# A change to a kernel

A Trainium2 kernel in raw Bass. Each change is traced through the code before it is run; then its result is given, and at the end why.

## The inputs

From the reference program:

~~~python
D_MODEL = 2048
BATCH = 1
SEQ = 256
DEPTH = 1
GRID_W = 64
CTX_LEN = 256
EPS = 1e-6
MLA_HEADS = 8
MLA_NOPE = 128
MLA_ROPE = 64
MLA_V = 128
MLA_Q_RANK = 512
MLA_KV_RANK = 512
MLA_SCALE = (MLA_NOPE + MLA_ROPE) ** -0.5
ROPE_BASE = 10000.0
NA_HEADS = 4
NA_HEAD_DIM = 128
NA_KH = 8
NA_KW = 16
NA_SCALE = NA_HEAD_DIM ** -0.5
FN_GROUPS = 4
FN_CH = 128
MLA_WIDTH = MLA_HEADS * MLA_V
NA_WIDTH = NA_HEADS * NA_HEAD_DIM
FN_WIDTH = FN_GROUPS * FN_CH
MIX_WIDTH = MLA_WIDTH + NA_WIDTH + FN_WIDTH
IN_SPLITS = (MLA_Q_RANK, MLA_KV_RANK, MLA_ROPE, NA_WIDTH, NA_WIDTH, NA_WIDTH, FN_WIDTH)
IN_COLS = sum(IN_SPLITS)
D_FF = 5632
CONV_W = 3
Q_BLOCK = 128
HEAD_DIM = 64
A_Q_HEADS = 16
A_KV_HEADS = 4
A_GROUP = A_Q_HEADS // A_KV_HEADS
WINDOW = 128
B_HEADS = 16
BLOCK = 128
D_FF_2 = ((8 * D_MODEL // 3 + 255) // 256) * 256
A_Q_W = A_Q_HEADS * HEAD_DIM
A_KV_W = A_KV_HEADS * HEAD_DIM
B_W = B_HEADS * HEAD_DIM
IN_WIDTH = sum(IN_SPLITS_2)
_drawn_inputs = setup_inputs
def setup_inputs(seed=0):
    out = dict(first_inputs(seed))
    for name, value in second_inputs(seed + 1).items():
        if name != "x":
            out[name + "_2"] = value
    return out
def setup_inputs(seed=0):
    import zlib
    import numpy as np
    out = dict(_drawn_inputs(seed))
    spreads = {}
    factors = {'g_attn': 7.577,
     'g_ffn': 3.292,
     'g_q': 8.0,
     'g_kv': 8.0,
     'na_rpb': 8.0,
     'conv_b': 4.058,
     'norm_mix_g_2': 5.144,
     'sink_logits_2': 17.777,
     'norm_ffn_g_2': 4.065,
     'norm_final_g_2': 7.653}
    for name, (base, spread) in spreads.items():
        noise = np.random.default_rng([zlib.crc32(name.encode()), seed]).standard_normal(out[name].shape)
        drawn = base * np.exp(spread * noise) if base else spread * noise
        out[name] = __import__('jax').numpy.asarray(drawn.astype(out[name].dtype))
    for name, factor in factors.items():
        out[name] = (out[name] * factor).astype(out[name].dtype)
    return out
~~~

## The kernel

This version passes the check below. Parts that the changes do not touch are left out, as marked.

~~~python
from contextlib import ExitStack
import numpy as np
import concourse.bass as bass
from concourse import mybir
F32 = mybir.dt.float32
F32R = mybir.dt.float32r
ALU = mybir.AluOpType
ACT = mybir.ActivationFunctionType
AX_X = mybir.AxisListType.X
P = 128
D = 2048
T = 256
KT = D // P
FF = 5632
FT = FF // P
R = 4
RR = 6
LEAD = R
LAG = 2
CH = 1024
GW = 512
CPG = KT // 2
EPS = 1e-6
BIG = 1e30
MLA_H, NOPE, ROPE, VD, RANK = 8, 128, 64, 128, 512
RT = RANK // P
MLA_SCALE = (NOPE + ROPE) ** -0.5
NA_H, NA_ROWS, GRID_W, NA_KH, NA_KW = 4, 4, 64, 8, 16
# ... lines 29 to 44 left out
CHUNKS = []
# ... lines 46 to 58 left out
N_CHUNKS = len(CHUNKS)
AT = {q: c for c, q in enumerate(CHUNKS)}
BASE = {s: AT[(s, 0)] for s in dict.fromkeys(q[0] for q in CHUNKS)}
# ... lines 62 to 79 left out
SEQ = []
for _c in range(N_CHUNKS):
    SEQ.append(("weights", _c))
    for _ in range(EXTRA.get(_c, 0)):
        SEQ.append(("extra", sum(q[0] == "extra" for q in SEQ)))
POS = {q: i for i, q in enumerate(SEQ)}
FIRST_EXTRA = {}
_n = 0
for _c in range(N_CHUNKS):
    FIRST_EXTRA[_c] = _n
    _n += EXTRA.get(_c, 0)
OUT_K = [0, 1, 2, 3, 6, 7, 4, 5]
TURN = 2 * CPG
SUMS = {}
N_SUMS = 0
for _s, _n in (("out", 8), ("up", 88), ("down", 16), ("qa", 8), ("kva", 2), ("qkb", 16),
# ... lines 96 to 101 stand in the diff
for _s, _n in (("kva", 2), ("vb", 4)):
    ROWS[_s] = N_ROWS
    N_ROWS += _n
NORM = {}
_t = 0
for _i, (_s, _n) in enumerate((("ffn", KT), ("fin", KT), ("mix2", KT), ("ffn2", KT), ("fin2", KT))):
    NORM[_s] = (_t, 0, _i, _n)
    _t += 0 if _s == "fin" else _n
def host_tables():
# ... lines 111 to 143 left out
    tri = (k >= q).astype(f)
    stick = np.concatenate([strict, np.zeros((P, P), f), strict, tri], axis=1)
    qi, ki = np.arange(P)[:, None], np.arange(2 * P)[None, :]
    dist = P + qi - ki
# ... lines 148 to 154 stand in the diff
            return ctx.enter_context(nc.semaphore(name))
        top = [-(-nc.sbuf_base // 32) * 32]
        def place(name, shape, dt=F32, at=None):
            size = 4 * int(np.prod(shape[1:]))
            if at is None:
                at = top[0]
                top[0] += -(-size // 32) * 32
            assert at + size <= nc.sbuf_usable_end, (name, at + size - nc.sbuf_usable_end)
            return nc.alloc_sbuf_tensor_at(name, shape, dt, offset=at), at
        K1 = 1024
        raw, _ = place("raw", [P, RR, CH])
        hi, _ = place("hi", [P, R, CH], F32R)
        lo, _ = place("lo", [P, R, CH], F32R)
        x, home = place("x", [P, KT, T])
        tmp, tmp_at = place("tmp", [P, 4, T])
        base, _ = place("base", [P, 2 * P + 2])
        ident, ones, pick = base[:, 0:P], base[:, P:2 * P], base[0:4, 2 * P:2 * P + 2]
        vecs, _ = place("vecs", [P, NV])
        cvec, _ = place("cvec", [P, 2, KT])
        csil, _ = place("csil", [P, KT, 2])
        csplit, _ = place("csplit", [P, KT, 4], F32R)
        mrows, _ = place("mrows", [P, 2, 2 * P])
        first_mod, _ = place("first_mod", [P, KT, 4])
        first_gain, _ = place("first_gain", [P, KT, 2])
        late_part, _ = place("late_part", [P, 4 * KT, 2])
        late, _ = place("late", [P, 4 * KT])
        ffn_gain, _ = place("ffn_gain", [P, KT])
        mask, _ = place("mask", [P, GRID_W])
        std, _ = place("std", [P, T])
        rinv, _ = place("rinv", [P, 2, T])
        small, _ = place("small", [P, 8 * 24])
# ... lines 186 to 188 left out
        pair, both_at = place("pair", [P, KT, 2, T], F32R)
        reg = top[0]
        assert reg + 96 * K1 <= nc.sbuf_usable_end, reg + 96 * K1 - nc.sbuf_usable_end
        both, _ = place("both", [P, KT, 2, 2, T], F32R, both_at)
        holes, _ = place("holes", [P, 2 * KT, 2, T], F32, both_at)
        xc, _ = place("xc", [P, KT, 2, T], at=reg + 32 * K1)
        kn, _ = place("kn", [P, NA_H, 2, T], at=reg + 32 * K1)
        vn, _ = place("vn", [P, 4, GW], at=reg + 40 * K1)
        cqn, _ = place("cqn", [P, RT, 2, T], F32R, reg + 48 * K1)
        qn, _ = place("qn", [P, NA_H, T], at=reg + 48 * K1)
        f_sb, _ = place("f_sb", [P, 2, GW], at=reg + 52 * K1)
        bias, _ = place("bias", [P, NA_H, 2, T], at=reg + 56 * K1)
        ckvn, _ = place("ckvn", [P, RT, 2, 2 * T], F32R, reg + 64 * K1)
        prob, _ = place("prob", [P, 2, 2, 2 * T], at=reg + 64 * K1)
        probT, _ = place("probT", [P, 2, 4, T], at=reg + 72 * K1)
        c_bc, _ = place("c_bc", [P, D], at=reg + 80 * K1)
        qnope, _ = place("qnope", [P, MLA_H, T], at=home)
        qrope, _ = place("qrope", [P, MLA_H // 2, T], at=home + 8 * K1)
        kre, _ = place("kre", [P, 2, T], at=home + 12 * K1)
        kro, _ = place("kro", [P, 2, T], at=home + 14 * K1)
        dft, _ = place("dft", [P, 4 * T + 2 * P], at=reg)
        wfn, _ = place("wfn", [P, FN_G, P], at=reg + 5 * K1)
        uv, _ = place("uv", [P, FN_G, 2 * T], at=reg + 7 * K1)
        spec, _ = place("spec", [P, FN_G, T], at=reg + 15 * K1)
        hid, _ = place("hid", [P, FT, 2, T], F32R, reg)
        sq_acc, _ = place("sq_acc", [P, 2, 2, T], at=reg + 88 * K1)
        sq_slot, _ = place("sq_slot", [P, 2, 2, T], at=reg + 92 * K1)
        gate, _ = place("gate", [P, 4, T], at=reg + 88 * K1)
        val, _ = place("val", [P, 4, T], at=reg + 92 * K1)
        qa, _ = place("qa", [P, PAIRS, T], at=reg)
        ka, _ = place("ka", [P, 2, T], at=reg + 8 * K1)
        va, _ = place("va", [P, 2, A_KV * HD], at=reg + 10 * K1)
        qkb, _ = place("qkb", [P, 2 * PAIRS, T], at=reg + 12 * K1)
        vb, _ = place("vb", [P, 2, B_H * HD], at=reg + 28 * K1)
        gates, _ = place("gates", [P, 2 * KT, T], at=reg + 36 * K1)
        W3 = 3 * P
        sa, _ = place("sa", [P, 2, 2, W3], at=reg + 68 * K1)
        saT, _ = place("saT", [P, 2, 2, W3], at=reg + 74 * K1)
        sp_, _ = place("sp_", [P, 2, 2, W3], at=reg + 80 * K1)
        zb, _ = place("zb", [P, 3, 2, W3], at=reg + 86 * K1)
# ... lines 229 to 234 stand in the diff
            o = VEC[name][0] + i
            return vecs[:, o:o + n]
        def half(bank, i):
            return ps[:, bank, i * T:(i + 1) * T]
# ... lines 239 to 247 left out
        x_again, stored = sem("x_again"), sem("stored")
        hi_ready, lo_ready, weights_used, extra_used = sem("hi_ready"), sem("lo_ready"), sem("weights_used"), sem("extra_used")
# ... lines 250 to 271 left out
        sums_ready, rows_copied, resid = sem("sums_ready"), sem("rows_copied"), sem("resid")
        sq_piece, sq_added, sq_sum, mix_ms, x_between = (sem("sq_piece"), sem("sq_added"), sem("sq_sum"), sem("mix_ms"),
                                                         sem("x_between"))
        std_ready, rinv_ready, scaled, norm_hi, norm_lo = (sem("std_ready"), sem("rinv_ready"), sem("scaled"),
# ... lines 276 to 280 left out
        m_hi, m_lo = sem("m_hi"), sem("m_lo")
        sw_scores, sw_biased, sw_max, sw_neg = sem("sw_scores"), sem("sw_biased"), sem("sw_max"), sem("sw_neg")
        sw_exps, sw_sum, sw_probs, sw_flip, sw_flipc = (sem("sw_exps"), sem("sw_sum"), sem("sw_probs"),
                                                       sem("sw_flip"), sem("sw_flipc"))
        sb_z, sb_zb, sb_ln, sb_sp, sb_suffix, sb_d, sb_a = (sem("sb_z"), sem("sb_zb"), sem("sb_ln"), sem("sb_sp"),
# ... lines 286 to 291 stand in the diff
        def split_view(part, c, k, n):
            return part[:, c % R, 0:k * n].rearrange("p (k n) -> p k n", k=k)
        def split_hi(e, a, b):
            for c in range(a, min(b, N_CHUNKS)):
                p = POS[("weights", c)]
                e.wait_ge(landed[p % RR], 16 * (p // RR + 1))
                if c >= R:
                    e.wait_ge(weights_used, c - R + 1)
                if CHUNKS[c][0] == "kr":
                    src = raw_of(p)[:, 0:CH // 2].rearrange("p (k n) -> p k n", n=ROPE)
                    dst = hi[:, c % R, :].rearrange("p (k j n) -> p k j n", j=2, n=ROPE)
                    e.activation(dst[:, :, 0], src, ACT.Copy)
                    e.activation(dst[:, :, 1], src, ACT.Copy).then_inc(hi_ready, 1)
                else:
                    e.activation(hi[:, c % R, :], raw_of(p), ACT.Copy).then_inc(hi_ready, 1)
        def split_lo(e, a, b):
            for c in range(a, min(b, N_CHUNKS)):
                p = POS[("weights", c)]
                e.wait_ge(hi_ready, c + 1)
                if CHUNKS[c][0] == "kr":
                    src = raw_of(p)[:, 0:CH // 2].rearrange("p (k n) -> p k n", n=ROPE)
                    dst = lo[:, c % R, :].rearrange("p (k j n) -> p k j n", j=2, n=ROPE)
                    top_ = hi[:, c % R, :].rearrange("p (k j n) -> p k j n", j=2, n=ROPE)
                    e.tensor_tensor(dst[:, :, 0], src, top_[:, :, 0].bitcast(F32), ALU.subtract)
                    e.tensor_tensor(dst[:, :, 1], src, top_[:, :, 1].bitcast(F32), ALU.subtract).then_inc(lo_ready, 1)
                else:
                    e.tensor_tensor(lo[:, c % R, :], raw_of(p), hi[:, c % R, :].bitcast(F32), ALU.subtract)\
                        .then_inc(lo_ready, 1)
                for i in range(FIRST_EXTRA[c], FIRST_EXTRA[c] + EXTRA.get(c, 0)):
                    late_dot(e, i)
        def late_dot(e, i):
# ... lines 323 to 326 left out
            e.tensor_tensor_reduce(out=raw_of(p), in0=raw_of(p), in1=c_bc[:, (i % 2) * CH:(i % 2 + 1) * CH], scale=1.0,
                                   scalar=0.0, op0=ALU.mult, op1=ALU.add,
                                   accum_out=late_part[:, i // 2, i % 2:i % 2 + 1]).then_inc(extra_used, 1)
        def late_bias(e, which):
            a, b = {"gt1": (0, KT), "second": (KT, 3 * KT), "gt2": (3 * KT, 4 * KT)}[which]
            n = {"gt1": 1, "second": 2, "gt2": 3}[which]
            e.wait_ge(extra_used, LATE_BY[which])
            e.tensor_tensor(late[:, a:b], late_part[:, a:b, 0], late_part[:, a:b, 1], ALU.add).then_inc(late_sum, 1)
# ... lines 335 to 342 stand in the diff
                    kt = ch * kpc + k
                    if need is not None:
                        need(kt)
                    last = jobs(kt, split_view(hi, c, kpc, w)[:, k], split_view(lo, c, kpc, w)[:, k],
                                kt == 0, kt == n_chunks * kpc - 1)
                last.then_inc(weights_used, 1)
        def features(e, bank, whi, wlo, act, first, last):
            out = ps[:, bank, :]
            both_ = act.rearrange("p s t -> p (s t)")
            if first:
                e.matmul(out, whi, both_, start=True, stop=False)
                return e.matmul(out[:, T:2 * T], wlo, act[:, 0, :], start=False, stop=False)
            e.matmul(out[:, T:2 * T], wlo, act[:, 0, :], start=False, stop=False)
            return e.matmul(out, whi, both_, start=False, stop=last)
        def three(e, out, whi, wlo, ahi, alo, first, last):
            e.matmul(out, whi, ahi, start=first, stop=False, skip_group_check=True)
            e.matmul(out, whi, alo, start=False, stop=False, skip_group_check=True)
            return e.matmul(out, wlo, ahi, start=False, stop=last, skip_group_check=True)
        def tokens(e, out, whi, wlo, ahi, alo, first, last):
            e.matmul(out, alo, whi, start=first, stop=False)
            e.matmul(out, ahi, wlo, start=False, stop=False)
# ... lines 364 to 369 stand in the diff
            e.dma_start(base[:], base_tab).then_inc(s_base, 16)
            def load(p):
                if p >= RR:
                    kind, i = SEQ[p - RR]
                    if kind == "weights":
                        e.wait_ge(lo_ready, i + 1)
# ... lines 376 to 386 left out
                load(4 + i)
            for p in range(8, 24):
                load(p)
            e.dma_start(c_bc[:], c_bc_d).then_inc(s_cbc, 16)
# ... lines 391 to 401 stand in the diff
        def square(e, n, src, scale=None):
            if n >= 2:
                e.wait_ge(sq_added, n - 1)
            if scale is None:
                e.activation(sq_slot[:, n % 2], src, ACT.Square).then_inc(sq_piece, 1)
            else:
                e.activation(sq_slot[:, n % 2, 0], src[:, 0], ACT.Square, scale=scale[:, 0:1])
                e.activation(sq_slot[:, n % 2, 1], src[:, 1], ACT.Square, scale=scale[:, 1:2]).then_inc(sq_piece, 1)
        def add_square(e, n, acc, first, apart=1):
            e.wait_ge(sq_piece, n + 1)
            if first:
                e.tensor_copy(acc, sq_slot[:, n % 2]).then_inc(sq_added, 1)
            else:
                e.wait_ge(sq_added, n + 1 - apart)
                e.tensor_tensor(acc, acc, sq_slot[:, n % 2], ALU.add).then_inc(sq_added, 1)
        def sum_squares(e, n, acc, bank):
            e.wait_ge(sq_added, n)
            for k in range(2):
                m = e.matmul(ps[:, bank, 0:T], ones, acc[:, k, :], start=(k == 0), stop=(k == 1))
            m.then_inc(sq_sum, 1)
        def root(e, name):
            idx, n = NORM[name][2], NORM[name][3]
            e.wait_ge(sq_sum, N_SUM[name])
            if idx >= 1:
                e.wait_ge(rinv_ready, idx)
            e.activation(std[:], ps[:, STAT[name], 0:T], ACT.Sqrt, bias=vec("eps"), scale=1.0 / (n * P))\
                .then_inc(std_ready, 1)
        def inv_rms(e, name, slot=0):
            idx = NORM[name][2]
            e.wait_ge(std_ready, idx + 1)
            e.reciprocal(rinv[:, slot, :], std[:]).then_inc(rinv_ready, 1)
            e.wait_ge(rinv_ready, idx + 1)
        def norm_scale(e, name, t, src, g, slot=0, out=None):
            if out is None:
                out = tmp[:, t % 4, :]
            e.scalar_tensor_tensor(out=out, in0=src, scalar=g, in1=rinv[:, slot, :], op0=ALU.mult, op1=ALU.mult)\
                .then_inc(scaled, 1)
# ... lines 439 to 477 left out
        RES = {"out": 0, "down": 16, "out2": 32, "down2": 48}
# ... lines 479 to 496 left out
        def _(e):
# ... lines 498 to 507 left out
            def first_hi(kt):
# ... lines 509 to 511 left out
                for v in range(2):
                    e.activation(t[:, v, :], t[:, v, :], ACT.Identity, bias=first_mod[:, kt, 2 + v:3 + v],
                                 scale=first_gain[:, kt, v:v + 1]).then_inc(xc_mod, 1)
# ... lines 515 to 559 left out
            for m in range(RT):
# ... lines 561 to 564 left out
                dst = sq_acc[:, 1] if m == 0 else sq_slot[:, (m - 1) % 2]
# ... lines 566 to 585 left out
            e.activation(rinv[:].rearrange("p s t -> p (s t)"), ps[:, 0, :], ACT.Sqrt, bias=vec("eps"),
                         scale=1.0 / RANK).then_inc(c_std, 1)
# ... lines 588 to 594 left out
            for r in range(NA_ROWS):
                a0 = NA_KH - 1 - r
                src = rpb[:, :, a0:a0 + NA_ROWS, :].rearrange("w h a c -> w h (a c)")
# ... lines 598 to 600 left out
            for gg in range(2):
                e.wait_ge(weights_used, BASE["ukv"] + 2 * (gg + 1))
                e.wait_ge(c_rinv, 3)
                for tt in range(4):
                    bk = ((1, 2, 3, 4), (5, 6, 7, 0))[gg][tt]
                    e.activation(holes[:, 4 * tt + 2 * gg:4 * tt + 2 * gg + 2, 1, :], by_two(ps[:, bk, :]), ACT.Copy,
                                 scale=small[:, 160 + tt:161 + tt]).then_inc(v_copied, 1)
# ... lines 608 to 610 left out
            for n in range(N + 2):
                h, t = n // 2, n % 2
                if n < N:
# ... lines 614 to 616 left out
                    src = ps[:, 3 + n % 3, :] if h < MLA_H else prob[:, h % 2, t, :]
                    e.activation(prob[:, h % 2, t, :], src, ACT.Exp, bias=small[:, 24 + n:25 + n],
                                 scale=MLA_SCALE if h < MLA_H else 1.0,
# ... lines 620 to 669 left out
            def onto_x(at, stage, size, squares_of):
                b = BASE[stage]
                end = b + 4 * size + LEAD
                e.preload_act_table_set("sqrt_and_others")
                for g in range(4):
                    to = min(b + (g + 1) * size + LEAD + CPG, end - 1)
                    split_hi(e, at, to)
                    at = max(at, to)
                    squares_of(g)
                split_hi(e, end - 1, end)
            def resid_squares(stage, n):
                def squares_of(g):
                    for i in range(2):
                        e.wait_ge(resid, RES[stage] + 4 * g + 2 * i + 2)
                        square(e, n + 2 * g + i, x[:, 4 * g + 2 * i:4 * g + 2 * i + 2, :])
                return squares_of
# ... lines 686 to 695 left out
            def ffn(s_up, s_down, n_ffn, conv):
                def turn(j):
                    b = BASE[s_up] + TURN * j
                    u = SUMS[s_up] + 8 * j
                    def centre_tap(group_, buf, m):
                        f = FT * group_ + m + 4 * j
                        e.activation(buf[:, m, :], tmp[:, m, :], ACT.Identity, bias=vec("conv_b", f),
                                     scale=vec("conv_w", 2 * FT + f)).then_inc(centre, 1)
                    def hidden(m):
# ... lines 705 to 759 left out
            for i in range(PAIRS + 2):
# ... lines 761 to 766 left out
                if i < PAIRS:
                    e.wait_ge(sw_neg, 2 * (i + 1))
                    e.activation(small[:, 128:132], small[:, 132:136], ACT.Exp).then_inc(sw_exps, 1)
                    for h in range(2):
                        for b_ in range(2):
                            q = slice(0, P) if b_ == 0 else slice(P, W3)
                            k = 2 * h + b_
                            e.activation(sa[:, i % 2, h, q], sa[:, i % 2, h, q], ACT.Exp,
                                         bias=small[:, 136 + k:137 + k],
                                         accum_out=small[:, 140 + k:141 + k]).then_inc(sw_exps, 1)
                hi_of(2)
                if i < PAIRS:
# ... lines 779 to 783 left out
                    e.activation(lnb[:], lnb[:], ACT.Exp, scale=-1.0).then_inc(sb_step, 1)
                    e.wait_ge(sb_step, 2 * i + 2)
                    e.activation(lnb[:], lnb[:], ACT.Ln, bias=1.0).then_inc(sb_ln, 1)
                hi_of(3)
                if 1 <= i <= PAIRS:
# ... lines 789 to 792 left out
                    e.activation(saT[:, n % 2], ps[:, 4:6, 0:W3], ACT.Copy).then_inc(sw_flipc, 1)
# ... lines 794 to 806 left out
                if i < PAIRS:
                    e.wait_ge(weights_used, BASE["gates"] + (i + 1) * CPG)
                    for q in range(2):
                        e.activation(gates[:, 4 * i + 2 * q:4 * i + 2 * q + 2, :].rearrange("p a t -> p (a t)"),
                                     ps[:, 2 * (i % 2) + q, :], ACT.Copy).then_inc(gates_raw, 1)
                for t in O2_AT.get(i, ()):
                    e.wait_ge(o2_raw, 2 * (t % 4) + 2)
                    e.activation(pair[:, 2 * t:2 * t + 2, 0, :], qkb[:, 2 * t:2 * t + 2, :], ACT.Copy).then_inc(o2_hi, 1)
# ... lines 815 to 818 left out
            for g in range(4):
                b = BASE["bra"] + g * 4 + LEAD
                open_gates(g)
                split_hi(e, b, b + 4)
            for g in range(4):
                b = BASE["brb"] + g * 4 + LEAD
                open_gates(4 + g)
                split_hi(e, b, b + 4)
                for m in range(4):
                    t = 4 * g + m
                    e.wait_ge(merged, t + 1)
                    e.activation(pair2[:, t, 0, :], gates[:, t, :], ACT.Copy).then_inc(m_hi, 1)
            onto_x(BASE["out2"] + LEAD, "out2", CPG, resid_squares("out2", SQ["ffn2"]))
# ... lines 832 to 839 stand in the diff
            e.tensor_tensor(csplit[:, :, 2:4], csil[:], csplit[:, :, 0:2].bitcast(F32), ALU.subtract)\
                .then_inc(csplit_lo, 1)
            split_lo(e, 0, 4)
            def modulation(kt):
                e.wait_ge(mod_turned, kt + 1)
                e.tensor_tensor(first_mod[:, kt], ps[:, 7, 0:4], vec("b_first", 4 * kt, 4), ALU.add).then_inc(mod_ready, 1)
                e.wait_ge(mod_ready, kt + 1)
                e.scalar_tensor_tensor(out=first_gain[:, kt], in0=first_mod[:, kt, 0:2], scalar=1.0,
                                       in1=vec("g_attn", kt).to_broadcast([P, 2]), op0=ALU.add, op1=ALU.mult)\
# ... lines 849 to 853 left out
            for i in range(4):
                split_lo(e, 4 + i, 5 + i)
                for kt in range(4 * i, 4 * i + 4):
                    e.wait_ge(sqx_piece, kt + 1)
                    if kt == 0:
                        e.tensor_copy(sq_acc[:, 0], sq_slot[:, 0]).then_inc(sqx_added, 1)
                    else:
                        e.wait_ge(sqx_added, kt)
                        e.tensor_tensor(sq_acc[:, 0], sq_acc[:, 0], sq_slot[:, kt % 2], ALU.add).then_inc(sqx_added, 1)
# ... lines 863 to 867 left out
            e.reciprocal(rinv[:], rinv[:]).then_inc(rinvx, 1)
# ... lines 869 to 885 left out
            for m in range(RT):
                e.wait_ge(cq_hi, m + 1 if m % 2 else m + 2)
                e.scalar_tensor_tensor(out=cqn[:, m, 1, :], in0=half(m // 2, m % 2), scalar=vec("g_q", m),
                                       in1=cqn[:, m, 0, :].bitcast(F32), op0=ALU.mult, op1=ALU.subtract).then_inc(cq_lo, 1)
# ... lines 890 to 914 left out
            for g in range(6):
                if g < 4:
                    e.wait_ge(weights_used, BASE["uqn"] + g + 1)
                    dst = qnope[:, 2 * g:2 * g + 2, :]
                else:
                    e.wait_ge(weights_used, BASE["uqr"] + 2)
                    dst = qrope[:, 2 * (g - 4):2 * (g - 4) + 2, :]
# ... lines 922 to 945 left out
            for n in range(N + 2):
                h, t = n // 2, n % 2
                if n < N:
# ... lines 949 to 964 left out
                    e.tensor_scalar(small[:, 24 + n:25 + n], small[:, n:n + 1],
                                    -(MLA_SCALE if h < MLA_H else 1.0), None, ALU.mult).then_inc(negmax, 1)
# ... lines 967 to 980 left out
                if n < N:
                    e.wait_ge(exps, n + 1)
                    e.reciprocal(small[:, 72 + n:73 + n], small[:, 48 + n:49 + n]).then_inc(recips, 1)
                    e.wait_ge(recips, n + 1)
                    pb = prob[:, h % 2, t, :]
                    e.tensor_scalar(pb, pb, small[:, 72 + n:73 + n], None, ALU.mult).then_inc(probs, 1)
# ... lines 987 to 1004 left out
            def sum_out(bank, out):
                e.tensor_reduce(out, ps[:, bank, :].rearrange("p (s t) -> p t s", s=2), AX_X, ALU.add)\
                    .then_inc(sums_ready, 1)
            def add_onto_x(t, src, gt):
                g = 1.0 if gt is None else late[:, gt + t:gt + t + 1]
                e.scalar_tensor_tensor(out=x[:, t, :], in0=src, scalar=g, in1=x[:, t, :], op0=ALU.mult, op1=ALU.add)\
                    .then_inc(resid, 1)
            def residual(stage, n, t, m, gt):
                e.wait_ge(sums_ready, SUMS[stage] + n + 1)
                add_onto_x(t, tmp[:, m, :], gt)
            def squared(name):
                def add(g):
# ... lines 1017 to 1025 stand in the diff
                    e.wait_ge(weights_used, b + (g + 1) * size)
                    for m in range(4):
                        if g:
                            e.wait_ge(resid, RES[stage] + 4 * (g - 1) + m + 1)
                        sum_out(4 * (g % 2) + m, tmp[:, m, :])
                        if m:
                            residual(stage, 4 * g + m - 1, 4 * g + m - 1, m - 1, gt)
                        split_lo(e, at, min(at + 2, end - 1))
# ... lines 1034 to 1040 stand in the diff
                split_lo(e, at, to)
                at = max(at, to)
                e.wait_ge(weights_used, b + (g + 1) * CPG)
                if g == 0:
                    e.wait_ge(x_again, 16)
                for m in range(4):
                    if g in (0, 3):
                        add_onto_x(4 * g + m, half((1 if g == 0 else 3) + m // 2, m % 2), GT1)
                    else:
                        if g == 2:
                            e.wait_ge(resid, 4 + m + 1)
                        sum_out(((3, 4, 5, 6), (7, 0, 1, 2))[g - 1][m], tmp[:, m, :])
# ... lines 1053 to 1059 left out
                if g == 2:
                    late_bias(e, "second")
                    e.scalar_tensor_tensor(out=ffn_gain[:], in0=late[:, SC2:SC2 + KT], scalar=1.0,
                                           in1=vec("g_ffn", 0, KT), op0=ALU.add, op1=ALU.mult).then_inc(late_gain, 1)
# ... lines 1064 to 1068 left out
            def ffn(s_up, s_down, n_ffn, conv, gt, then):
                def turn(j):
                    b = BASE[s_up] + TURN * j
                    u = SUMS[s_up] + 8 * j
                    def taps(group_, buf, m):
                        f = FT * group_ + m + 4 * j
                        e.wait_ge(centre, 4 * group_ + m + 1 + 8 * j)
                        e.scalar_tensor_tensor(out=buf[:, m, 1:T], in0=tmp[:, m, 0:T - 1], scalar=vec("conv_w", f),
                                               in1=buf[:, m, 1:T], op0=ALU.mult, op1=ALU.add).then_inc(sides, 1)
# ... lines 1078 to 1081 left out
                    def product(m):
# ... lines 1083 to 1086 left out
                        else:
                            e.wait_ge(sums_ready, u + 4 + m + 1)
                        e.tensor_tensor(val[:, m, :], val[:, m, :] if conv else tmp[:, m, :], gate[:, m, :],
                                        ALU.mult).then_inc(prod, 1)
                    def hidden_low(m):
                        e.wait_ge(hid_hi, 44 * n_ffn + m + 1 + 4 * j)
# ... lines 1093 to 1095 left out
                    e.wait_ge(weights_used, b + CPG)
# ... lines 1097 to 1105 left out
                    e.wait_ge(weights_used, b + 2 * CPG)
                    for m in range(4):
                        if not conv:
                            e.wait_ge(silu_done, 44 * n_ffn + m + 1 + 4 * j)
                        sum_out(4 + m, tmp[:, m, :])
# ... lines 1111 to 1114 left out
                        c = b + LEAD + 2 * CPG + 2 * m
                        split_lo(e, c, c + 2)
                    product(3)
                    for m in (1, 2, 3):
                        hidden_low(m)
                for j in range(11):
# ... lines 1121 to 1127 stand in the diff
            ffn("up", "down", 0, True, GT2, squared_twice)
            inv_rms(e, "fin")
            e.tensor_tensor(rinv[:, 1, :], rinv[:, 0, :], rinv[:, 0, :], ALU.mult).then_inc(mix_ms, 1)
            e.wait_ge(mix_ms, 1)
            e.wait_ge(sq_sum, 3)
            e.scalar_tensor_tensor(out=rinv[:, 1, :], in0=ps[:, STAT["mix2"], 0:T], scalar=1.0 / D, in1=rinv[:, 1, :],
                                   op0=ALU.mult, op1=ALU.mult).then_inc(mix_ms, 1)
            def block1_out(t):
                e.scalar_tensor_tensor(out=x[:, t, :], in0=x[:, t, :], scalar=vec("g_final", t), in1=rinv[:, 0, :],
                                       op0=ALU.mult, op1=ALU.mult).then_inc(x_between, 1)
# ... lines 1138 to 1151 left out
            for g in range(2):
# ... lines 1153 to 1155 left out
                e.wait_ge(weights_used, BASE["qa"] + (g + 1) * CPG)
# ... lines 1157 to 1162 left out
            e.wait_ge(weights_used, BASE["kva"] + CPG)
# ... lines 1164 to 1166 left out
            for g in range(4):
                split_lo(e, b + LEAD + g * CPG, b + LEAD + (g + 1) * CPG)
                e.wait_ge(weights_used, b + (g + 1) * CPG)
# ... lines 1170 to 1176 left out
            for i in range(PAIRS + 2):
# ... lines 1178 to 1213 left out
                if i < PAIRS:
# ... lines 1215 to 1219 left out
                    for h in range(2):
                        for b_ in range(2):
                            q = slice(0, P) if b_ == 0 else slice(P, W3)
                            k = 2 * h + b_
                            e.tensor_scalar(sa[:, i % 2, h, q], sa[:, i % 2, h, q], small[:, 152 + k:153 + k], None,
                                            ALU.mult).then_inc(sw_probs, 1)
# ... lines 1226 to 1244 left out
            for br, stage in enumerate(("bra", "brb")):
                for g in range(4):
                    b = BASE[stage] + g * 4
                    split_lo(e, b + LEAD, b + LEAD + 4)
                    e.wait_ge(weights_used, b + 4)
# ... lines 1250 to 1253 left out
                    for m in range(4):
                        t = 16 * br + 4 * g + m
                        e.wait_ge(sums_ready, SUMS[stage] + 4 * g + m + 1)
                        e.wait_ge(gate_open, 4 * br + g + 1)
                        e.tensor_tensor(gates[:, t, :], gates[:, t, :], tmp[:, m, :], ALU.mult).then_inc(gated, 1)
# ... lines 1259 to 1267 left out
                                e.wait_ge(m_hi, t + 1)
                                e.tensor_tensor(pair2[:, t, 1, :], gates[:, t, :], pair2[:, t, 0, :].bitcast(F32),
                                                ALU.subtract).then_inc(m_lo, 1)
            onto_x(BASE["out2"] + LEAD, "out2", CPG, None, BASE["up2"] + LEAD, squared("ffn2"))
# ... lines 1272 to 1280 stand in the diff
            e.wait_ge(csplit_lo, 1)
            def mod_half(kt, h):
                for i in (2 * h, 2 * h + 1):
                    c = AT[("mod", 4 * kt + i)]
                    e.wait_ge(lo_ready, c + 1)
# ... lines 1286 to 1288 left out
                    for k in range(4):
                        q = csplit[:, 4 * i + k, :]
                        e.matmul(out, q, split_view(hi, c, 4, 2 * P)[:, k], start=(i == 0 and k == 0), stop=False)
                        m = e.matmul(out, q, split_view(lo, c, 4, 2 * P)[:, k], start=False, stop=(i == 3 and k == 3))
                    m.then_inc(weights_used, 1)
# ... lines 1294 to 1307 left out
            def first(kt):
                c = AT[("a", kt)]
                e.wait_ge(lo_ready, c + 1)
# ... lines 1311 to 1318 left out
                r.then_inc(weights_used, 1)
            def rotary(i):
                c = AT[("kr", i)]
                e.wait_ge(lo_ready, c + 1)
# ... lines 1323 to 1326 left out
                r.then_inc(weights_used, 1)
# ... lines 1328 to 1573 left out
            def wide(banks, act, n=4):
                def jobs(kt, whi, wlo, first_, last):
# ... lines 1576 to 1589 left out
            e.wait_ge(resid, 4)
            group(e, BASE["out"] + 2 * CPG, CPG, 2, GW, wide((7, 0, 1, 2), po))
            e.wait_ge(sums_ready, SUMS["out"] + 2)
# ... lines 1593 to 1598 left out
            group(e, BASE["out"] + 3 * CPG, CPG, 2, GW, last_out)
            sum_squares(e, 8, sq_acc[:, 0], STAT["ffn"])
            def ffn(s_up, s_down, n_ffn, name, stat_no):
                e.wait_ge(std_ready, stat_no)
                for j in range(11):
                    for g in range(2):
                        e.wait_ge(sums_ready, SUMS[s_up] - 4 + 4 * g + 8 * j)
                        group(e, BASE[s_up] + (2 * j + g) * CPG, CPG, 2, GW, wide(range(4 * g, 4 * g + 4), px),
                              need=normed(name) if j == 0 and g == 0 else None)
                def hidden(kt):
                    e.wait_ge(hid_lo, 44 * n_ffn + kt + 1)
# ... lines 1610 to 1618 stand in the diff
            for g in range(2):
                group(e, BASE["qa"] + g * CPG, CPG, 2, GW, wide(range(4 * g, 4 * g + 4), px),
                      need=None if g else normed("mix2"))
            e.wait_ge(sums_ready, SUMS["qa"] + 4)
            def kva_jobs(kt, whi, wlo, first_, last):
                for m in range(2):
                    features(e, m, whi[:, m * P:(m + 1) * P], wlo[:, m * P:(m + 1) * P], px(kt), first_, last)
                for tt in range(2):
                    r = tokens(e, ps[:, 2 + tt, 0:T], whi[:, T:2 * T], wlo[:, T:2 * T], px(kt)[:, 0, tok(tt)],
                               px(kt)[:, 1, tok(tt)], first_, last)
                return r
            group(e, BASE["kva"], CPG, 2, GW, kva_jobs)
            e.wait_ge(sums_ready, SUMS["qa"] + 8)
            for g in range(4):
                if g == 1:
                    e.wait_ge(rows_copied, ROWS["kva"] + 2)
                e.wait_ge(sums_ready, SUMS["qkb"] - 4 + 4 * g)
                b = 4 - 4 * (g % 2)
                group(e, BASE["qkb"] + g * CPG, CPG, 2, GW, wide(range(b, b + 4), px))
            e.wait_ge(sums_ready, SUMS["qkb"] + 12)
# ... lines 1639 to 1645 left out
            e.wait_ge(sums_ready, SUMS["qkb"] + 16)
# ... lines 1647 to 1650 left out
            def bra_chunk(c):
                jobs = wide((0, 1, 2, 3), px)
                e.wait_ge(lo_ready, BASE["bra"] + c + 1)
                e.wait_ge(o2_lo, c + 1)
                for k in range(2):
                    kt = 2 * c + k
                    last = jobs(kt, split_view(hi, BASE["bra"] + c, 2, GW)[:, k],
                                split_view(lo, BASE["bra"] + c, 2, GW)[:, k], kt == 0, kt == PAIRS - 1)
                last.then_inc(weights_used, 1)
            def gate_chunks(g, a, b):
# ... lines 1661 to 1664 left out
                for ch in range(a, b):
                    c = BASE["gates"] + g * CPG + ch
                    e.wait_ge(lo_ready, c + 1)
                    for k in range(2):
                        kt = 2 * ch + k
                        whi, wlo = split_view(hi, c, 2, GW)[:, k], split_view(lo, c, 2, GW)[:, k]
                        for m in range(4):
                            out = ps[:, 2 * (g % 2) + m // 2, (m % 2) * T:(m % 2 + 1) * T]
                            w = slice(m * P, (m + 1) * P)
                            e.matmul(out, whi[:, w], pair[:, kt, 0, :], start=(kt == 0 and m % 2 == 0), stop=False,
                                     skip_group_check=True)
                            e.matmul(out, whi[:, w], pair[:, kt, 1, :], start=False, stop=False,
                                     skip_group_check=True)
                            last = e.matmul(out, wlo[:, w], pair[:, kt, 0, :], start=False, stop=(kt == KT - 1),
                                            skip_group_check=True)
# ... lines 1680 to 1733 left out
            def mix(n):
# ... lines 1735 to 1737 left out
                for br in range(2):
# ... lines 1739 to 1742 left out
                    c0 = slice(br * T, br * T + P)
# ... lines 1744 to 1778 left out
            for br, stage in enumerate(("bra", "brb")):
                for g in range(0 if br else 1, 4):
                    if br or g >= 2:
                        e.wait_ge(sums_ready, SUMS[stage] + 4 * (g - 1))
# ... lines 1783 to 1786 left out
                    group(e, BASE[stage] + 4 * g, 4, 2, GW, wide(range(b, b + 4), lambda kt: pair[:, 8 * br + kt]),
                          need=split_mix)
            e.wait_ge(sums_ready, SUMS["brb"] + 12)
            for g in range(4):
                e.wait_ge(sums_ready, SUMS["out2"] - 4 + 4 * g)
                b = 4 * (g % 2)
                group(e, BASE["out2"] + g * CPG, CPG, 2, GW, wide(range(b, b + 4), lambda kt: pair2[:, kt]),
# ... lines 1794 to 1800 stand in the diff
    wide = np.zeros(rpb.shape[:2] + (2 * GRID_W - 1,), rpb.dtype)
    o = GRID_W - NA_KW
    wide[:, :, o:o + 2 * NA_KW - 1] = rpb
    return np.stack([wide[:, :, GRID_W - 1 - w:2 * GRID_W - 1 - w] for w in range(GRID_W)])
def lay_stream(g):
    w_mod, w_in, w_uq, w_ukv = g["w_mod"][0], g["w_in"][0], g["w_uq"][0], g["w_ukv"][0]
    w_up, w_down, w_in2, w_up2, w_down2 = g["w_up"][0], g["w_down"][0], g["w_in_2"][0], g["w_ffn_in_2"][0], g["w_ffn_down_2"][0]
    modT = np.ascontiguousarray(w_mod[:, 2 * D:].T)
# ... lines 1809 to 1812 left out
    def plain(w, i, per, col0=0):
        g_, ch = i // per, i % per
# ... lines 1815 to 1817 left out
    for p, (kind, i) in enumerate(SEQ):
# ... lines 1819 to 1840 left out
        elif s == "out":
            g_, ch = i // CPG, OUT_K[i % CPG]
            out[p] = rows(g["w_out"][0], 2 * ch, 2, (g_ * GW, (g_ + 1) * GW))
        elif s in ("up", "up2"):
            g_, ch = i // CPG, i % CPG
# ... lines 1846 to 1891 left out
def kernel(**inputs):
    import concourse.bacc as bacc
    from concourse.bass_utils import run_bass_kernel_spmd
    arrays = lay_out(inputs)
    nc = bacc.Bacc("TRN2", target_bir_lowering=False, num_devices=1, dynamic_dma_scratch_size=4096)
    maps, args = {}, []
    for name in _ORDER:
# ... lines 1899 to 1905 stand in the diff
~~~

## The check

Each version is built for the chip and then run in the instruction-level simulator with its race detector on. The run must end, and the outputs must be finite and agree with the reference within bounds. A version can fail by a data race, a semaphore race, a deadlock, NaN or inf, wrong values, a read of memory that it has not written, or a refusal by the build. The simulator fills memory that was never written with NaN and refuses most reads of bytes that still belong to an earlier tile. The race detector takes semaphore waits and drains, with what follows from them, as order. Queue order serves between TensorE's matmuls and transposes, except in the row-tile case below; on another engine it does not order a compute instruction's write after an earlier compute instruction's read, whatever the distance. It also counts as data races, when nothing orders them, two engines on one PSUM bank and 32-partition quadrant, reads included; two matmuls from different row tiles of one tiling mode into one bank and quadrant; and two Pool instructions in which different Q7 cores both read or both write the same 16 partitions, the cores being counted from each operand's start partition. A wait on an engine's compute instruction covers its earlier compute instructions. Most reads of SBUF or PSUM bytes last written under another tensor's name are refused, padding included.

## Change 1, to the kernel above

~~~diff
--- before.py
+++ after.py
@@ -96,6 +96,7 @@
                ("bra", 16), ("brb", 16), ("out2", 16), ("up2", 88), ("down2", 16)):
     SUMS[_s] = N_SUMS
     N_SUMS += _n
+TAIL = [(0, 0), (0, 1), (1, 0), (2, 0), (2, 1), (1, 1), (3, 0), (3, 1)]
 O2_AT = {7: (0, 1), 8: (2,), 9: (3, 4, 5, 6, 7)}
 ROWS = {}
 N_ROWS = 0
@@ -148,7 +149,7 @@
     dist = np.where((dist >= 0) & (dist < P), dist, BIG).astype(f)
     return dict(base_tab=base, rope_tab=rope, dft_tab=dft, na_mask=na_mask, stick_tab=stick, dist_tab=dist)
 def two_blocks(nc, stream, cvec_d, c_bc_d, vecs_d, xc_d, x_d, rpb, w_fnet, base_tab, rope_tab, dft_tab, na_mask,
-               stick_tab, dist_tab, outT):
+               stick_tab, dist_tab, out_d):
     ctx = ExitStack()
     with ctx:
         def sem(name):
@@ -229,6 +230,8 @@
         lnb, _ = place("lnb", [P, 2, W3], at=tmp_at)
         dist, _ = place("dist", [P, 2 * P], at=reg + 95 * K1)
         stick, _ = place("stick", [P, 4 * P], at=rope_at)
+        xg, _ = place("xg", [P, KT, T], at=both_at)
+        out_sb, _ = place("out_sb", [P, 2, D], at=both_at + 16 * K1)
         pair2, _ = place("pair2", [P, KT, 2, T], F32R, reg)
         ps = ctx.enter_context(nc.psum_tensor("ps", [P, 8, 512], F32))
         def vec(name, i=0, n=1):
@@ -286,6 +289,9 @@
                                                            sem("sb_suffix"), sem("sb_d"), sem("sb_a"))
         sb_step = sem("sb_step")
         mixed2, o2_raw, o2_hi, o2_lo = sem("mixed2"), sem("o2_raw"), sem("o2_hi"), sem("o2_lo")
+        column_done, last_square, final_gain = sem("column_done"), sem("last_square"), sem("final_gain")
+        tok_sum, tok_std, tok_rinv, tok_turned = sem("tok_sum"), sem("tok_std"), sem("tok_rinv"), sem("tok_turned")
+        out_act, out_dve = sem("out_act"), sem("out_dve")
         block = ctx.enter_context(nc.Block())
         def raw_of(p):
             return raw[:, p % RR, :]
@@ -335,8 +341,8 @@
             e.wait_ge(late_sum, n)
             e.tensor_tensor(late[:, a:b], late[:, a:b], vec("b_late", a, b - a), ALU.add).then_inc(late_mod, 1)
             e.wait_ge(late_mod, n)
-        def group(e, c0, n_chunks, kpc, w, jobs, need=None):
-            for ch in range(n_chunks):
+        def group(e, c0, n_chunks, kpc, w, jobs, need=None, left=0):
+            for ch in range(n_chunks - left):
                 c = c0 + ch
                 e.wait_ge(lo_ready, c + 1)
                 for k in range(kpc):
@@ -364,6 +370,18 @@
             return e.matmul(out, ahi, whi, start=False, stop=last)
         def tok(tt):
             return slice(tt * P, (tt + 1) * P)
+        def by_column(e, c, banks, act, kt0):
+            e.wait_ge(lo_ready, c + 2)
+            for m in range(4):
+                for k in range(4):
+                    ch = c + k // 2
+                    r = features(e, banks[m], split_view(hi, ch, 2, GW)[:, k % 2, tok(m)],
+                                 split_view(lo, ch, 2, GW)[:, k % 2, tok(m)], act(kt0 + k), False, k == 3)
+                    if m == 3 and k == 1:
+                        r.then_inc(weights_used, 1)
+                r.then_inc(column_done if m < 3 else weights_used, 1)
+        def to_tokens(q, tt):
+            return ps[:, 2 * q + tt, :], out_sb[:, tt, q * GW:(q + 1) * GW]
         @block.sync
         def _(e):
             e.dma_start(cvec[:], cvec_d).then_inc(s_c, 16)
@@ -391,11 +409,10 @@
             e.dma_start(rope[:], rope_tab).then_inc(s_rope, 16)
             for p in range(24, len(SEQ)):
                 load(p)
-            ov = outT.rearrange("(t p) n -> p t n", p=P)
-            for i in range(4):
-                e.wait_ge(scaled, NORM["fin2"][0] + 4 * (i + 1))
-                e.dma_start(ov[:, 4 * i:4 * i + 4, :], x[:, 4 * i:4 * i + 4, :]).then_inc(stored, 16)
-            e.wait_ge(stored, 64)
+            for n, (q, tt) in enumerate(TAIL):
+                e.wait_ge(out_dve if n % 2 else out_act, n // 2 + 1)
+                e.dma_start(out_d[tt * P:(tt + 1) * P, q * GW:(q + 1) * GW], to_tokens(q, tt)[1]).then_inc(stored, 16)
+            e.wait_ge(stored, 128)
         STAT = {"ffn": 0, "fin": 0, "mix2": 1, "ffn2": 0, "fin2": 0}
         SQ = {"ffn": 0, "fin": 8, "ffn2": 24, "fin2": 32}
         N_SUM = {"ffn": 1, "fin": 2, "ffn2": 4, "fin2": 5}
@@ -832,8 +849,29 @@
             root(e, "ffn2")
             norm_hi_part(e, "ffn2")
             ffn("up2", "down2", 1, False)
-            onto_x(BASE["down2"] + LEAD + CPG, "down2", FT // 2, resid_squares("down2", SQ["fin2"]))
-            root(e, "fin2")
+            def final_tiles(g):
+                for i in range(2):
+                    t = 4 * g + 2 * i
+                    if t < KT - 2:
+                        e.wait_ge(resid, RES["down2"] + t + 2)
+                        square(e, SQ["fin2"] + 2 * g + i, x[:, t:t + 2, :])
+                    for a in range(2):
+                        if t == KT - 2:
+                            e.wait_ge(resid, RES["down2"] + t + a + 1)
+                            if a == 0:
+                                e.wait_ge(sq_added, SQ["fin2"] + 6)
+                            e.activation(sq_slot[:, 1, a], x[:, t + a, :], ACT.Square).then_inc(last_square, 1)
+                        e.activation(xg[:, t + a, :], x[:, t + a, :], ACT.Copy, scale=vec("g_final2", t + a))\
+                            .then_inc(final_gain, 1)
+            onto_x(BASE["down2"] + LEAD + CPG, "down2", FT // 2, final_tiles)
+            e.wait_ge(tok_sum, 1)
+            e.activation(small[:, 0:2], ps[:, 3, 0:2], ACT.Sqrt, bias=vec("eps"), scale=1.0 / D).then_inc(tok_std, 1)
+            e.wait_ge(tok_rinv, 1)
+            for n in range(0, 8, 2):
+                q, tt = TAIL[n]
+                src, dst = to_tokens(q, tt)
+                e.wait_ge(tok_turned, n + 1)
+                e.activation(dst, src, ACT.Copy, scale=small[:, 2 + tt:3 + tt]).then_inc(out_act, 1)
         @block.vector
         def _(e):
             e.wait_ge(csplit_hi, 1)
@@ -1017,9 +1055,9 @@
                     for i in range(2):
                         add_square(e, SQ[name] + 2 * g + i, sq_acc[:, 0], g == 0 and i == 0)
                 return add
-            def onto_x(at, stage, size, gt, end, squared_):
+            def onto_x(at, stage, size, gt, end, squared_, groups=4):
                 b = BASE[stage]
-                for g in range(4):
+                for g in range(groups):
                     to = min(b + (g + 1) * size + LEAD, end - 1)
                     split_lo(e, at, to)
                     at = max(at, to)
@@ -1034,7 +1072,7 @@
                         at = min(at + 2, end - 1)
                     residual(stage, 4 * g + 3, 4 * g + 3, 3, gt)
                     squared_(g)
-                split_lo(e, end - 1, end)
+                split_lo(e, max(at, end - 1), end)
             b, end = BASE["out"], BASE["up"] + LEAD
             for g in range(4):
                 to = min(b + (g + 1) * CPG + LEAD, end - 1)
@@ -1121,7 +1159,8 @@
                     turn(j)
                 if conv:
                     late_bias(e, "gt2")
-                onto_x(BASE[s_down] + LEAD + CPG, s_down, FT // 2, gt, BASE[s_down] + 4 * (FT // 2) + LEAD, then)
+                onto_x(BASE[s_down] + LEAD + CPG, s_down, FT // 2, gt, BASE[s_down] + 4 * (FT // 2) + LEAD, then,
+                       4 if conv else 3)
             def squared_twice(g):
                 for i in range(4):
                     add_square(e, SQ["fin"] + 4 * g + i, sq_acc[:, i % 2], g == 0 and i < 2, 2)
@@ -1272,9 +1311,24 @@
             inv_rms(e, "ffn2")
             norm_apply(e, "ffn2", lambda t: vec("g_ffn2", t))
             ffn("up2", "down2", 1, False, None, squared("fin2"))
-            inv_rms(e, "fin2")
-            for t in range(KT):
-                norm_scale(e, "fin2", t, x[:, t, :], vec("g_final2", t), out=x[:, t, :])
+            for m in range(4):
+                if m < 3:
+                    e.wait_ge(column_done, m + 1)
+                else:
+                    e.wait_ge(weights_used, N_CHUNKS)
+                e.wait_ge(resid, RES["down2"] + 8 + m + 1)
+                sum_out(4 + m, tmp[:, m, :])
+                residual("down2", 12 + m, 12 + m, m, None)
+                if m == 2:
+                    add_square(e, SQ["fin2"] + 6, sq_acc[:, 0], False)
+            e.wait_ge(tok_std, 1)
+            e.reciprocal(small[:, 2:4], small[:, 0:2]).then_inc(tok_rinv, 1)
+            e.wait_ge(tok_rinv, 1)
+            for n in range(1, 8, 2):
+                q, tt = TAIL[n]
+                src, dst = to_tokens(q, tt)
+                e.wait_ge(tok_turned, n + 1)
+                e.tensor_scalar(dst, src, small[:, 2 + tt:3 + tt], None, ALU.mult).then_inc(out_dve, 1)
         @block.tensor
         def _(e):
             e.wait_ge(s_base, 16)
@@ -1610,9 +1664,13 @@
                 for g in range(4):
                     e.wait_ge(sums_ready, SUMS[s_down] - 4 + 4 * g)
                     b = 4 * (g % 2)
+                    last = g == 3 and n_ffn
                     group(e, BASE[s_down] + g * FT // 2, FT // 2, 2, GW, wide(range(b, b + 4), lambda kt: hid[:, kt]),
-                          need=hidden if g == 0 else None)
-                e.wait_ge(sums_ready, SUMS[s_down] + 16)
+                          need=hidden if g == 0 else None, left=2 if last else 0)
+                    if last:
+                        by_column(e, N_CHUNKS - 2, range(4, 8), lambda kt: hid[:, kt], FT - 4)
+                if not n_ffn:
+                    e.wait_ge(sums_ready, SUMS[s_down] + 16)
             ffn("up", "down", 0, "ffn", NORM["ffn"][2] + 1)
             sum_squares(e, 24, sq_acc[:, 0], STAT["fin"])
             sum_squares(e, 24, sq_acc[:, 1], STAT["mix2"])
@@ -1794,7 +1852,33 @@
                       need=None if g else lambda kt: e.wait_ge(m_lo, kt + 1))
             sum_squares(e, 32, sq_acc[:, 0], STAT["ffn2"])
             ffn("up2", "down2", 1, "ffn2", NORM["ffn2"][2] + 1)
-            sum_squares(e, 40, sq_acc[:, 0], STAT["fin2"])
+            def tok_squares(sq, first, last):
+                for tt in range(2):
+                    m = e.matmul(ps[:, 3, tt:tt + 1], sq[:, tok(tt)], ones[:, 0:1], start=first and tt == 0, stop=last,
+                                 skip_group_check=True)
+                return m
+            def turn_out(n):
+                q, tt = TAIL[n]
+                e.wait_ge(final_gain, 4 * q + 4)
+                if q >= 2:
+                    e.wait_ge(sums_ready, SUMS["down2"] + 8 + 2 * q + tt + 1)
+                for i in range(4):
+                    m = e.transpose(ps[:, 2 * q + tt, i * P:(i + 1) * P], xg[:, 4 * q + i, tok(tt)], ident)
+                m.then_inc(tok_turned, 1)
+            e.wait_ge(sq_added, SQ["fin2"] + 7)
+            for k in range(2):
+                tok_squares(sq_acc[:, 0, k], k == 0, False)
+            e.wait_ge(last_square, 1)
+            tok_squares(sq_slot[:, 1, 0], False, False)
+            turn_out(0)
+            turn_out(1)
+            e.wait_ge(last_square, 2)
+            tok_squares(sq_slot[:, 1, 1], False, True).then_inc(tok_sum, 1)
+            for n in (2, 3, 4):
+                turn_out(n)
+            e.wait_ge(tok_std, 1)
+            for n in (5, 6, 7):
+                turn_out(n)
 _ORDER = ("stream", "cvec", "c_bc", "vecs", "xc", "x", "rpb", "w_fnet", "base_tab", "rope_tab", "dft_tab", "na_mask",
           "stick_tab", "dist_tab")
 def toeplitz(rpb):
@@ -1899,7 +1983,7 @@
         a = np.ascontiguousarray(arrays[name])
         maps[f"in_{name}"] = a
         args.append(nc.dram_tensor(f"in_{name}", a.shape, mybir.dt.from_np(a.dtype), kind="ExternalInput").ap())
-    args.append(nc.dram_tensor("outT", (D, T), F32, kind="ExternalOutput").ap())
+    args.append(nc.dram_tensor("out", (T, D), F32, kind="ExternalOutput").ap())
     two_blocks(nc, *args)
     r = run_bass_kernel_spmd(nc, [maps], core_ids=[0])
-    return np.ascontiguousarray(r.results[0]["outT"].T)[None]
+    return r.results[0]["out"][None]
~~~

### Trace

1. The hunks, in order.
- `TAIL` lists eight (q, tt) pairs.
- The output argument becomes `out_d`, of shape (T, D).
- `xg` is placed at `both_at` (16 KiB) and `out_sb` at `both_at + 16 * K1` (16 KiB).
- Nine semaphores are added: `column_done`, `last_square`, `final_gain`, four `tok_*`, `out_act`, `out_dve`.
- `group` gets `left`, which shortens its chunk loop.
- `by_column` and `to_tokens` are new; the first works on banks 4 to 7 and the last two chunks.
- The sync queue stores eight blocks, `stored` reaching 128.
- ScalarE gets `final_tiles`, a root into `small[:, 0:2]`, and four scaled copies.
- VectorE `onto_x` gets `groups`, and its last line becomes `split_lo(e, max(at, end - 1), end)`. `ffn` passes 3 groups when `conv` is false.
- The VectorE tail handles tiles 12 to 15 by column, then a reciprocal and four scaled copies.
- TensorE `ffn` uses `left=2` and `by_column` for the last group, and gets `tok_squares` and `turn_out`.
- The host returns `out` without a transpose.

2. Memory. `pair` is 16·2·256·4 = 32768 bytes at `both_at`. `xg` takes bytes 0 to 16383 of it and `out_sb` takes 16384 to 32767, so no space is added. Can ScalarE write `xg` while TensorE still reads `pair` for up2? The write of tiles 0 and 1 comes after `e.wait_ge(resid, RES["down2"] + t + 2)`. That `resid` comes from VectorE after `e.wait_ge(weights_used, b + (g + 1) * size)` in down2, whose matmuls come after all up2 matmuls on TensorE, and MATMULs complete in program order. `xg` is read only by transposes after `final_gain`, under its own name. Closed.

3. Operands of the new work. `e.activation(..., ACT.Copy, scale=vec("g_final2", t + a))` takes a [P, 1] scale in SBUF, a form the Trainium skill's ScalarE page allows. The transposes write F32 blocks of 128 columns in one bank each. The VectorE scaling reads one tensor from PSUM. The stores read SBUF and write DRAM. No refusal is seen here.

4. `by_column` counts. Down2 has FT // 2 = 22 chunks per group, so with b = BASE["down2"], N_CHUNKS = b + 88. Its final wait on `N_CHUNKS` in the VectorE tail fits down2 being the last stage. `group` with `left=2` runs ch = 0..19, that is chunks b+66 to b+85 and kt 0..39. `by_column` takes chunks b+86 and b+87 with kt 40..43. For m = 0, 1, 2 it raises `column_done`; for m = 3 it raises `weights_used` at k = 1 and at k = 3. The total reaches b + 88. The sums go on in banks 4 to 7 with `first` False. Closed on the TensorE side, provided `e.wait_ge(lo_ready, c + 2)`, that is b + 88, can be met.

5. Who raises `lo_ready` to b + 88? Only `split_lo` does, on VectorE, once per chunk. The call in `ffn` is `onto_x(b + LEAD + CPG, ..., 22, gt, b + 88 + LEAD, then, 3)`. With LEAD = 4 and CPG = 8, `at` starts at b+12 and `end` is b+92.
- g = 0: `to` = min(b+26, b+91) = b+26. Chunks b+12 to b+25 are split. The wait is for `weights_used` b+22. Four m trips split two chunks each, and `at` becomes b+34.
- g = 1: `to` = b+48, chunks b+34 to b+47. The wait is for b+44. `at` becomes b+56.
- g = 2: `to` = b+70, chunks b+56 to b+69. The wait is for b+66. The four m trips split b+70 to b+77, and `at` becomes b+78.
The old g = 3 trip would have set `to` = b+91 and split b+78 to b+87. With `groups` = 3 it does not run.

6. Does the changed last line pick up those chunks? `split_lo(e, max(at, end - 1), end)` gives max(b+78, b+91) = b+91, so the call is `split_lo(e, b+91, b+92)`. Inside, `range(a, min(b, N_CHUNKS))` is range(b+91, b+88), which is empty. More generally `at` never exceeds `end - 1`, because both updates cap it there, so this `max` always gives `end - 1` and the edit changes nothing. Chunks b+78 to b+87, ten of them, get no low half here.

7. Is there a later split? After `ffn("up2", "down2", 1, False, None, squared("fin2"))` the VectorE tail begins with `e.wait_ge(column_done, m + 1)` at m = 0. Nothing in the printed tail calls `split_lo`. `squared` calls only `add_square`. The whole of `onto_x` is printed between its two hunks and the context lines, so no omitted line hides a split there.

8. Does TensorE get to those chunks? Group 3 begins after `e.wait_ge(sums_ready, SUMS[s_down] - 4 + 12)`, that is, eight drained tiles, which g = 0 and g = 1 provide. It runs ch = 0..11, chunks b+66 to b+77. VectorE can split b+77 once `hi_ready` is b+78, which needs `weights_used` b+74; TensorE reaches that while VectorE is in its g = 2 trips, since chunks up to b+73 are split before. At ch = 12 it waits for `lo_ready` >= b+79, and `lo_ready` stays at b+78.

9. The cycle. TensorE waits for `lo_ready` b+79, which only VectorE can raise. VectorE waits for `column_done` 1, which only `by_column` raises, after ch = 19. ScalarE's `split_hi` can make the high halves up to b+81 (`weights_used` b+78 allows c - 3 <= b+78) and then waits for `weights_used` b+79. Sync waits for `out_act`. No queue can move.

10. Remaining places, briefly. `tok_squares` in bank 3 comes after `resid` 14 of down2 at the least through `last_square`, so group 2's tile reads of banks 0 to 3 are finished. `last_square` for tile 14 writes `sq_slot[:, 1, 0]` after `sq_added` reaches 38; piece 37, the last user of slot 1, was added by then. `add_square(e, SQ["fin2"] + 6, ...)` at m = 2 comes after `resid` 14, which the VectorE trip itself raised, so ScalarE can supply the piece. `turn_out(n)` with q >= 2 waits for `sums_ready` 8 + 2q + tt + 1, which covers banks 4 to 7 one by one. `small[:, 0:4]` is written before it is read, through `tok_std` and `tok_rinv`. None of these fails before the stop, and most come after it.

11. Weighing. The only fault found is the ten unsplit chunks, and it is certain on every schedule: `groups` drops the trip that split them and `max(at, end - 1)` starts past N_CHUNKS. Nothing earlier in the run is altered in a way that would race or give a wrong value first. The forecast is a hang in the last group of down2, with TensorE waiting on `lo_ready` and VectorE on `column_done`.

Verdict before the run: it deadlocks (chance of passing: 3 in 100).

### Result

The version deadlocked.

~~~text
DeadlockException: Deadlock detected!
simulate(): machine quiescent with 41 timeline(s) still parked — deadlock:
  core 0 I-10975: parked on SemWait { wait: SyncWait { sync_type: semaphore, id: 238, ant_name: Some("column_done"), wait_mode: sem_ge_imm, wait_value: Some(1), wait_reg: None }, receive_overhead_ns: 11 }
  core 0 I-2144: parked on SemWait { wait: SyncWait { sync_type: semaphore, id: 119, ant_name: Some("lo_ready"), wait_mode: sem_ge_imm, wait_value: Some(879), wait_reg: None }, receive_overhead_ns: 0 }
  core 0 I-27553: parked on SemWait { wait: SyncWait { sync_type: semaphore, id: 119, ant_name: Some("lo_ready"), wait_mode: sem_ge_imm, wait_value: Some(879), wait_reg: None }, receive_overhead_ns: 29 }
~~~

## Trying a fix

Steps 5, 6 and 9 found it. The parked `lo_ready` wait for 879 is b + 79 with b = 800, `column_done` 1 is the VectorE tail, and `max(at, end - 1)` must give way to `at`, so that chunks 878 to 887 are split.

~~~diff
--- before.py
+++ after.py
@@ -1073,5 +1073,5 @@
                     residual(stage, 4 * g + 3, 4 * g + 3, 3, gt)
                     squared_(g)
-                split_lo(e, max(at, end - 1), end)
+                split_lo(e, at, end)
             b, end = BASE["out"], BASE["up"] + LEAD
             for g in range(4):
~~~

After three groups `at` is b+78, so the last call splits b+78 to b+87 and `range` stops at N_CHUNKS. With four groups `at` is already `end - 1`, so the other calls keep their chunks. ScalarE makes these high halves before `final_tiles(3)`, and none needs more than `weights_used` b+84, so no new cycle forms. The risk is a fault in the tail, which the hang hid; its bank, square and token counts recount cleanly. Chance of passing: 88 in 100.

The patched version passed the check.

The run confirms that every chunk now gets its low half and that the new tail, which the hang had hidden, passes in the simulator; the patched version was not run on a chip. The patch cures the fault, and the only waits it adds are the `hi_ready` waits inside the ten restored splits, which the version before the change also made. It gives up nothing of the change: the column-wise finish, the token-major store and the three-group loop all stay. No other printed place needs the same mending.

## Why change 1 failed

The rule comes from the code: a wait needs an increment that can still run, and here the only one would have to come from an engine that has already moved on to wait for its consumer. Before the change the fourth trip of `onto_x` split these chunks. A chip would hang too, because the Trainium skill's page on hangs lists an unsatisfiable set of semaphore waits as a cause; not run there.

The trace in hindsight. Steps 5 to 7 decided it, and their numbers recount correctly. Step 9 is false in "Sync waits for `out_act`": the load for chunk b+84 reuses the raw slot of chunk b+78, six positions back if no extra chunk stands this late (that table is left out), and waits for `lo_ready` b+79, so the store loop is never reached. The first wait for 879 in the message likely belongs to this load. Step 10 is false in "at the least through `last_square`": the first `tok_squares` is gated by `sq_added` 39, whose piece 38 needs `resid` 14 of down2, while `last_square` 1 needs `resid` 15. The bank 3 conclusion stands. The pass of the patched version settles, for the simulator, the tail accesses that step 10 closed. Step 5's "Only `split_lo` does" was read from the printed lines alone; the stop at 879 bears it out for these chunks.

To carry over. When a loop that also feeds a producer loses its last trip, run its cursor to the end and check that the clean-up call starts at that cursor and covers every remaining chunk before the consumer's wait.
